# A change to a kernel

A Trainium2 kernel in Tile. Each change is traced through the code before it is run; then its result is given, and at the end why.

## The inputs

From the reference program:

~~~python
D_MODEL = 1024
BATCH = 1
SEQ = 128
DEPTH = 2
DEC_BATCH = 1
DEC_SEQ = 512
PAST_LEN = 128
GRID_W = 64
HEAD_DIM = 64
N_EVEN = (DEPTH + 1) // 2
N_ODD = DEPTH // 2
H_A = 8
Q_RANK = 256
KV_RANK = 128
NOPE_A = 64
ROPE_A = 32
V_A = 64
QK_A = NOPE_A + ROPE_A
H_B = 8
NA_ROWS = 8
NA_COLS = 16
H_C = 8
KV_C = 2
H_D = 8
KV_D = 2
SWA_HALF = 128
QBLOCK = 128
ROPE_THETA = 10000.0
EPS = 1e-6
NEG_INF = -1e30
EVEN_SPLITS = (Q_RANK, KV_RANK, ROPE_A, H_A * V_A, H_B * HEAD_DIM, H_B * HEAD_DIM, H_B * HEAD_DIM, H_B * HEAD_DIM)
EVEN_IN = sum(EVEN_SPLITS)
EVEN_MIX = H_A * V_A + H_B * HEAD_DIM
ODD_SPLITS = (H_C * HEAD_DIM, KV_C * HEAD_DIM, KV_C * HEAD_DIM, H_C * HEAD_DIM, H_D * HEAD_DIM, KV_D * HEAD_DIM, KV_D * HEAD_DIM, H_D * HEAD_DIM)
ODD_IN = sum(ODD_SPLITS)
ODD_MIX = H_C * HEAD_DIM + H_D * HEAD_DIM
kernel_name = 'hybrid_diffusion_prefix_trunk_step'
~~~

The reference program's inputs, by name, type and shape:

~~~text
x_prompt: float32 [1, 128, 1024]
x_sample: float32 [1, 512, 1024]
cache_mla_ckv: float32 [1, 1, 128, 128]
cache_mla_krope: float32 [1, 1, 128, 32]
cache_na_k: float32 [1, 1, 8, 128, 64]
cache_na_v: float32 [1, 1, 8, 128, 64]
cache_gqa_k: float32 [1, 1, 2, 128, 64]
cache_gqa_v: float32 [1, 1, 2, 128, 64]
cache_swa_k: float32 [1, 1, 2, 128, 64]
cache_swa_v: float32 [1, 1, 2, 128, 64]
c: float32 [1, 1024]
c_ctx: float32 [1024]
norm_g: float32 [2, 1024]
w_mod: float32 [2, 1024, 3072]
b_mod: float32 [2, 3072]
w_in_even: float32 [1, 1024, 2976]
mla_qa_g: float32 [1, 256]
w_q_up: float32 [1, 256, 768]
mla_kva_g: float32 [1, 128]
w_kv_up: float32 [1, 128, 1024]
mla_q_g: float32 [1, 96]
mla_k_g: float32 [1, 96]
na_q_g: float32 [1, 64]
na_k_g: float32 [1, 64]
na_rpb: float32 [1, 8, 15, 31]
w_out_even: float32 [1, 1024, 1024]
w_in_odd: float32 [1, 1024, 2560]
gqa_q_g: float32 [1, 64]
gqa_k_g: float32 [1, 64]
swa_q_g: float32 [1, 64]
swa_k_g: float32 [1, 64]
swa_sink: float32 [1, 8]
w_out_odd: float32 [1, 1024, 1024]
~~~

## The kernel

This version passes the check below. Parts that the changes do not touch are left out, as marked.

~~~python
from contextlib import ExitStack
import numpy as np
import concourse.bass as bass
import concourse.tile as tile
from concourse import mybir
from concourse._compat import with_exitstack
F32 = mybir.dt.float32
F32R = mybir.dt.float32r
AF = mybir.ActivationFunctionType
OP = mybir.AluOpType
AX = mybir.AxisListType
PSUM = bass.MemoryType.PSUM
DRAM = bass.MemoryType.DRAM
D = 1024
EPS = 1e-6
# ... lines 16 to 22 stand in the diff
NGD = 2
NW, NRAW = 9, 4
C_G, C_B, C_NAQ, C_NAK, C_MQ, C_MK, N_COLS = 0, 16, 64, 65, 66, 67, 68
R_QA, R_KVA, R_NAK, R_MQ, R_MK = 0, 256, 384, 512, 576
R_GQ, R_GK, R_SQ, R_SK, R_SINK, N_ROWS = 640, 768, 896, 1024, 1152, 1160
@with_exitstack
def trunk_kernel(ctx: ExitStack, tc: tile.TileContext, a: dict):
    nc = tc.nc
    V, S, G, T = nc.vector, nc.scalar, nc.gpsimd, nc.tensor
    dma = nc.sync.dma_start
    def pool(name, side="left", bufs=1, space=None):
        kw = dict(name=name, bufs=bufs, reuse_waits="tile")
        if space is not None:
            kw["space"] = space
        else:
            kw["side"] = side
        return tc.alloc_tile_pool(**kw)
    psum = pool("psum", space=PSUM)
    def ps_s():
        return psum.tile([128, 2, 512], F32, tag="S", name="ps_s", bufs=2)
    def ps_t():
        return psum.tile([128, 512], F32, tag="T", name="ps_t", bufs=4)
# ... lines 45 to 47 left out
    wp = pool("wp")
# ... lines 49 to 58 left out
    dma(out=cT, in_=a["cT"])
    dma(out=cols, in_=a["cols"])
    dma(out=ident, in_=a["ident"])
    V.memset(sc, 0.0)
    ce = const.tile([128, 8, 2], F32, name="ce")
    S.activation(out=ce, in_=cT, func=AF.Exp, scale=-1.0)
    V.tensor_scalar(out=ce, in0=ce, scalar1=1.0, scalar2=None, op0=OP.add)
    V.reciprocal(out=ce, in_=ce)
    V.tensor_tensor(out=sc[:, :, 0:2], in0=cT, in1=ce, op=OP.mult)
    for l in range(2):
        V.tensor_scalar(out=bs1[:, 8 * l:8 * l + 8], in0=cols[:, C_B + 24 * l + 8:C_B + 24 * l + 16],
                        scalar1=1.0, scalar2=None, op0=OP.add)
    V.tensor_scalar(out=gcol[:, 0:1], in0=cols[:, C_NAQ:C_NAQ + 1], scalar1=-(64 ** -0.5), scalar2=None, op0=OP.mult)
    V.tensor_scalar(out=gcol[:, 1:2], in0=cols[:, C_NAK:C_NAK + 1], scalar1=1.0, scalar2=None, op0=OP.mult)
    V.tensor_scalar(out=gcol[:, 2:3], in0=cols[:, C_MQ:C_MQ + 1], scalar1=-(96 ** -0.5), scalar2=None, op0=OP.mult)
    V.tensor_scalar(out=gcol[:, 3:4], in0=cols[:, C_MK:C_MK + 1], scalar1=1.0, scalar2=None, op0=OP.mult)
    epsc = const.tile([128, 1], F32, name="epsc")
    V.memset(epsc, EPS)
    def rstd(p, ss, n, d, nm, bias=None):
# ... lines 78 to 80 left out
        S.activation(out=y, in_=ss, func=AF.Ln, scale=1.0 / d, bias=epsc if bias is None else bias)
        if bias is None:
            V.tensor_scalar(out=w, in0=ss, scalar1=-0.5 / d, scalar2=-0.5 * EPS, op0=OP.mult, op1=OP.add)
        else:
            V.tensor_scalar(out=w, in0=ss, scalar1=1.0 / d, scalar2=bias, op0=OP.mult, op1=OP.add)
            V.tensor_scalar(out=w, in0=w, scalar1=-0.5, scalar2=None, op0=OP.mult)
        hold["act"] = S.activation(out=y, in_=y, func=AF.Exp, scale=-0.5).ins
# ... lines 88 to 92 left out
        V.scalar_tensor_tensor(out=y, in0=t, scalar=1.5, in1=y, op0=OP.add, op1=OP.mult)
        return y
    def seg(src, off, n, nseg=1, stride=0):
        X = src.shape[1]
        def f(k):
            return bass.AP(tensor=src.tensor, offset=src.offset + k * 128 * X + off,
                           ap=[[X, 128], [stride, nseg], [1, n]])
# ... lines 100 to 111 left out
    for l, w in ((0, a["w_out_even"]), (1, a["w_out_odd"])):
        for hf in range(2):
            chunks["WO%d%d" % (l, hf)] = (seg(w, 512 * hf, 512), 1, 512)
    EARLY = (range(4, 8), range(4))
    LATE = (range(4), range(4, 8))
    def wo_pieces(l):
        return [("WO%d%d" % (l, hf), k) for ks in (EARLY[l], LATE[l]) for hf in range(2) for k in ks]
    pieces = [(c, k) for c in ("BP0", "BP1", "BP2", "BP3", "E0", "GA") for k in range(8)] + wo_pieces(0)
    pieces += [(c, k) for c in ("C1", "GC", "C2", "D1", "GD") for k in range(8)] + wo_pieces(1)
    raws, W = {}, {}
    st = {"load": 0, "conv": 0}
    def load_raw():
# ... lines 124 to 129 left out
        t = wp.tile([128, 512], F32, tag="raw", name="raw", bufs=NRAW)
        dma(out=t[:, 0:ns * n].rearrange("p (s n) -> p s n", s=ns), in_=f(k))
        raws[i] = t
    hold = {}
    def split_w(dst_hi, dst_lo, src, i):
        S.activation(out=dst_hi, in_=src, func=AF.Copy)
        (V if i % 2 else G).tensor_tensor(out=dst_lo, in0=src, in1=f32(dst_hi), op=OP.subtract)
    def after(key, f):
        with tc.issue_after(hold[key]):
            f()
    wextra = []
    def wtile():
# ... lines 142 to 147 left out
        return wp.tile([128, 2, 512], F32R, tag="W", name="W", bufs=NW)
    def conv(odd=None):
# ... lines 150 to 158 left out
        split_w(t[:, 0, 0:w], t[:, 1, 0:w], r[:, 0:w], i if odd is None else odd)
        W[c, k] = t
        load_raw()
    PASS = ((0, 0), (0, 1), (1, 0))
    def wmod_load(p, l, c0s, n, bufs):
        t = p.tile([128, 8, len(c0s) * n], F32, tag="wm", name="wm", bufs=bufs)
        src = a["w_mod"]
        for i, c0 in enumerate(c0s):
            hold["wm"] = dma(out=t[:, :, i * n:(i + 1) * n],
                in_=bass.AP(tensor=src.tensor, offset=src.offset + l * D * 3 * D + c0,
                            ap=[[3 * D, 128], [128 * 3 * D, 8], [1, n]])).ins
        return t
    def matvec(wm, n, out, ps):
        for r in range(2):
            for g in range(4):
                T.matmul(ps[32 * g:32 * g + 32, 0:n], lhsT=sc[:, 4 * r + g, :], rhs=wm[:, 4 * r + g, 0:n],
                         start=(r == 0), stop=(r == 1))
        S.activation(out=out, in_=ps[:, 0:n], func=AF.Copy)
    def mod_cols(p, ms, ps):
        for u in range(2):
            T.transpose(ps[:, 128 * u:128 * u + 128], ms[:, 128 * u:128 * u + 128], ident)
        mc = p.tile([128, 2, 2], F32, tag="mc", name="mc", bufs=2)
        V.tensor_reduce(out=mc, in_=ps[:, 0:256].rearrange("p (u g v) -> p u v g", u=2, g=4)[:, :, 0:2], axis=AX.X, op=OP.add)
        return mc
    def mod_T(l, j, p, ms, ps):
        mc = mod_cols(p, ms, ps)
        V.tensor_scalar(out=modS[:, l, j, :], in0=mc[:, 0], scalar1=bs1[:, 8 * l + j:8 * l + j + 1],
                        scalar2=cols[:, C_G + 8 * l + j:C_G + 8 * l + j + 1], op0=OP.add, op1=OP.mult)
        V.tensor_scalar(out=modB[:, l, j, :], in0=mc[:, 1], scalar1=cols[:, C_B + 24 * l + j:C_B + 24 * l + j + 1],
                        scalar2=None, op0=OP.add)
    def mod_G(l, i, p, ms, ps):
        mc = mod_cols(p, ms, ps)
        for u in range(2):
# ... lines 192 to 199 stand in the diff
                T.transpose(ps[:, 128 * i:128 * i + 128], modG[:, l, 4 * h + i, which:which + 1].to_broadcast([128, 128]),
                            ident)
            copy_ps(gb[:, 512 * h:512 * h + 512], ps)
        return gb
    def xrow(x, t, perm):
        if t == 4:
            return a["x_prompt"]
        src = a["x_sample"]
        if perm:
            return bass.AP(tensor=src.tensor, offset=src.offset + 16 * t * D, ap=[[D, 16], [64 * D, 8], [1, D]])
        return src[128 * t:128 * t + 128, :]
    def norm_rows(p, x):
        j = p.tile([128, 1024], F32, tag="junk", name="junk", bufs=1)
        ss = p.tile([128, 1], F32, tag="nss", name="nss", bufs=2)
        S.activation(out=j, in_=x, func=AF.Square, accum_out=ss)
        r = rstd(p, ss, 1, D, "n")
        V.tensor_scalar(out=x, in0=x, scalar1=r, scalar2=None, op0=OP.mult)
    def h_evac(hT, l, j, n0, n, ps, p, v, mix=False):
        sc_, sh_ = modS[:, l, j, v:v + 1], modB[:, l, j, v:v + 1]
        hi, lo = hT[:, j, 0, n0:n0 + n], hT[:, j, 1, n0:n0 + n]
        hold["h"] = S.activation(out=hi, in_=ps, func=AF.Identity, scale=sc_, bias=sh_).ins
        t = p.tile([128, n], F32, tag="h32_%d" % n, name="h32", bufs=2)
        if mix and j % 2:
            S.activation(out=t, in_=ps, func=AF.Identity, scale=sc_, bias=sh_)
        else:
            V.tensor_scalar(out=t, in0=ps, scalar1=sc_, scalar2=sh_, op0=OP.mult, op1=OP.add)
        (V if mix and j % 2 or l == 0 and j == 7 else G).tensor_tensor(out=lo, in0=t, in1=f32(hi), op=OP.subtract)
    def tok_units(hT, t, c, c0, c1, post, last):
        box = {}
        def unit(k0):
            def f():
                if k0 == 0:
                    box["ps"] = ps_t()
                ps = box["ps"]
                for k in (k0, k0 + 1):
                    for i, (x, y) in enumerate(PASS):
                        T.matmul(ps[:, 0:c1 - c0], lhsT=hT[:, k, x, 128 * t:128 * t + 128],
                                 rhs=W[c, k][:, y, c0:c1], start=(k == 0 and i == 0), stop=(k == 7 and i == 2))
                if last:
                    conv()
                    conv()
                if k0 == 6:
                    post(t, ps)
            return f
        return [(6 * (c1 - c0) / 2.4, unit(k)) for k in (0, 2, 4, 6)]
    def gate_units(hT, c, c0, dst, p, last, bufs=2):
        box = {}
        def unit(hf, k0):
            def f():
                if hf == 0 and k0 == 0:
                    box["g"] = dst()
                if k0 == 0:
                    box["ps"] = ps_t()
                ps, g = box["ps"], box["g"]
                for k in (k0, k0 + 1):
                    for i, (x, y) in enumerate(PASS):
                        T.matmul(ps[:, 0:320], lhsT=W[c, k][:, x, c0:c0 + 128],
                                 rhs=hT[:, k, y, 320 * hf:320 * hf + 320],
                                 start=(k == 0 and i == 0), stop=(k == 7 and i == 2))
                if last and hf == 1:
                    conv()
                    conv()
                if k0 == 6:
                    gs = g[:, 320 * hf:320 * hf + 320]
                    e = p.tile([128, 320], F32, tag="ge", name="ge", bufs=bufs)
                    S.activation(out=e, in_=ps[:, 0:320], func=AF.Exp, scale=-1.0)
                    S.activation(out=e, in_=e, func=AF.Ln, bias=1.0)
                    S.activation(out=e, in_=e, func=AF.Exp, scale=-1.0)
                    V.tensor_tensor(out=gs, in0=ps[:, 0:320], in1=e, op=OP.mult)
            return f
        return [(6 * 320 / 2.4, unit(hf, k)) for hf in range(2) for k in (0, 2, 4, 6)]
    filler = []
    credit = [0.0]
    def fill(ns):
        credit[0] += ns
        while filler and credit[0] > 0:
            c, f = filler.pop(0)
# ... lines 277 to 285 left out
    def copy_ps(out, in_):
        evn[0] += 1
        if evn[0] % 2:
            V.tensor_copy(out, in_)
        else:
            S.activation(out=out, in_=in_, func=AF.Copy)
    def softmax_fin(P, den, n, w):
        V.reciprocal(out=den, in_=den)
        G.tensor_tensor(out=P, in0=P, in1=den[:, :, None].to_broadcast([128, n, w]), op=OP.mult)
# ... lines 295 to 301 left out
    def band_pair(p, Q, KH, KL, Vt, nb, sink, y, g, perm, budget, mid=None, late=False, pre=None):
# ... lines 303 to 306 left out
        def scores(j):
# ... lines 308 to 313 left out
            qs = slice(128 * j, 128 * j + 128)
            for e in range(2):
                T.matmul(s[:, e, 0:w], lhsT=Q[e][:, qs], rhs=KH[e][:, 128 * b0:128 * b1], start=True, stop=False)
            for e in range(2):
                T.matmul(s[:, e, 0:w], lhsT=Q[e][:, qs], rhs=KL[e][:, 128 * b0:128 * b1], start=False, stop=True)
            P = p.tile([128, 2, 512], F32, tag="P", name="P", bufs=3)
            m = p.tile([128, 2], F32, tag="m", name="m", bufs=4)
            den = p.tile([128, 2], F32, tag="den", name="den", bufs=4)
            if j < 4:
                n0 = BANDS[j][3]
                for e in range(2):
                    V.tensor_tensor_reduce(out=P[:, e, 0:w], in0=s[:, e, 0:w], in1=nb[e][:, n0:n0 + w], scale=1.0,
                                           scalar=3e38 if sink is None else sink[e][1], op0=OP.add, op1=OP.min,
                                           accum_out=m[:, e:e + 1])
                src = P
            else:
                V.tensor_reduce(out=m, in_=s[:, :, 0:w], axis=AX.X, op=OP.min)
                if sink is not None:
                    for e in range(2):
                        V.tensor_tensor(out=m[:, e:e + 1], in0=m[:, e:e + 1], in1=sink[e][1], op=OP.min)
                src = s
            for e in range(2):
                S.activation(out=P[:, e, 0:w], in_=src[:, e, 0:w], func=AF.Exp, scale=-1.0, bias=m[:, e:e + 1],
                             accum_out=den[:, e:e + 1])
            if sink is not None:
# ... lines 339 to 341 left out
                V.tensor_tensor(out=den, in0=den, in1=es, op=OP.add)
            if j < 4 and late:
                V.reciprocal(out=den, in_=den)
                G.tensor_copy(out=rden[:, j].rearrange("p (e d) -> p e d", e=2), in_=den[:, :, None].to_broadcast([128, 2, 64]))
# ... lines 346 to 351 left out
            else:
                G.tensor_tensor(out=P[:, :, 0:w], in0=P[:, :, 0:w], in1=den[:, :, None].to_broadcast([128, 2, w]),
                                op=OP.mult)
            Ps[j] = (P, w)
        def transp(j):
            P, w = Ps.pop(j)
            if j == 4:
                ps = ps_t()
                for e in range(2):
                    T.transpose(ps[:, 128 * e:128 * e + 128], P[:, e, 0:128], ident)
                pt = p.tile([128, 256], F32, tag="PTp", name="PTp", bufs=1)
                copy_ps(pt, ps[:, 0:256])
                return pt
            for e in range(2):
                ps = ps_t()
                for b in range(w // 128):
                    T.transpose(ps[:, 128 * b:128 * b + 128], P[:, e, 128 * b:128 * b + 128], ident)
                i0 = BANDS[j][2]
                copy_ps(PT[e].rearrange("p b q -> p (b q)")[:, 128 * i0:128 * i0 + w], ps[:, 0:w])
        def prompt_out(pt):
            ps = ps_t()
            for e in range(2):
                T.matmul(ps[64 * e:64 * e + 64, 0:128], lhsT=Vt("p", e), rhs=pt[:, 128 * e:128 * e + 128],
                         start=True, stop=True)
            V.tensor_tensor(out=y(512, 640), in0=ps[:, 0:128], in1=g[:, 512:640], op=OP.mult)
        def norm_gate():
            ps = ps_t()
            for j in range(4):
                T.transpose(ps[:, 128 * j:128 * j + 128], rden[:, j], ident)
            V.tensor_tensor(out=g[:, 0:512], in0=ps, in1=g[:, 0:512], op=OP.mult)
        def out():
            o = ps_t()
            parts = (("c", 0, 2, 0), ("c", 11, 2, 256), (0, 1, 2, 0), (1, 2, 3, 0), (2, 6, 3, 128), (3, 10, 2, 256))
            for i, (kc, i0, nj, q0) in enumerate(parts):
                for e in range(2):
                    T.matmul(o[64 * e:64 * e + 64, q0:q0 + 128 * nj], lhsT=Vt(kc, e),
                             rhs=PT[e][:, i0:i0 + 3 * (nj - 1) + 1:3, :], start=(i == 0), stop=(i == len(parts) - 1),
# ... lines 389 to 397 left out
        if pre is not None:
# ... lines 399 to 405 left out
        if mid is not None:
# ... lines 407 to 415 left out
    class Full:
        def __init__(self, p, npair, prep, score, Vt, y, gates, g0, perm, budget, tail=None):
            self.__dict__.update(locals())
            self.P, self.PT, self.Pp = {}, {}, {}
        def gate(self, i):
            return self.gates[self.g0 + i]
        def s_step(self, h, t):
# ... lines 423 to 425 left out
            P = p.tile([128, 640], F32, tag="P", name="P", bufs=4)
# ... lines 427 to 434 left out
        def p_step(self, i):
# ... lines 436 to 439 left out
            P = p.tile([128, 2, 128], F32, tag="Pp", name="Pp", bufs=1)
# ... lines 441 to 448 left out
        def t_step(self, h, t):
# ... lines 450 to 453 left out
            P = self.P[h, t]
            ps = ps_t()
            for b in range(4):
                T.transpose(ps[:, 128 * b:128 * b + 128], P[:, 128 * b:128 * b + 128], ident)
            copy_ps(PT[:, 0:4, 128 * t:128 * t + 128], ps.rearrange("p (b q) -> p b q", b=4))
            if t % 2:
                ps = ps_t()
                for u in range(2):
                    T.transpose(ps[:, 128 * u:128 * u + 128], self.P.pop((h, t - 1 + u))[:, 512:640], ident)
                copy_ps(PT[:, 4, 128 * (t - 1):128 * (t + 1)], ps[:, 0:256])
        def pt_step(self, i):
            p = self.p
            P = self.Pp.pop(i)
            ps = ps_t()
            for e in range(2):
                T.transpose(ps[:, 128 * e:128 * e + 128], P[:, e, :], ident)
            pt = p.tile([128, 256], F32, tag="PTp", name="PTp", bufs=1)
            copy_ps(pt, ps[:, 0:256])
            ps = ps_t()
            for e in range(2):
                T.matmul(ps[64 * e:64 * e + 64, 0:128], lhsT=self.Vt(4, 2 * i + e), rhs=pt[:, 128 * e:128 * e + 128],
                         start=True, stop=True)
            V.tensor_tensor(out=self.y[i][:, 512:640], in0=ps[:, 0:128], in1=self.gate(i)[:, 512:640], op=OP.mult)
        def out(self, i):
            o = ps_t()
            for kc in range(5):
                for e in range(2):
                    T.matmul(o[64 * e:64 * e + 64, :], lhsT=self.Vt(kc if kc < 4 else 5, 2 * i + e),
                             rhs=self.PT[2 * i + e][:, kc, :], start=(kc == 0), stop=(kc == 4))
            gate_mul(self.y[i][:, 0:512], o, self.gate(i)[:, 0:512], self.perm)
        def run(self):
# ... lines 485 to 490 left out
            for n in range(len(steps) + LAG):
# ... lines 492 to 500 left out
                if n >= LAG:
# ... lines 502 to 504 left out
                    else:
                        self.t_step(*x)
                        if x[0] % 2 and x[1] == 3:
                            fill(self.budget)
                            if self.tail is not None and x[0] // 2 == self.npair - 1:
                                self.tail()
                            self.out(x[0] // 2)
    def hi_lo(p, hi, lo, src, gain=None):
        if gain is None:
            S.activation(out=hi, in_=src, func=AF.Copy)
            V.tensor_tensor(out=lo, in0=src, in1=f32(hi), op=OP.subtract)
        else:
            S.activation(out=hi, in_=src, func=AF.Copy, scale=gain)
            V.scalar_tensor_tensor(out=lo, in0=src, scalar=gain, in1=f32(hi), op0=OP.mult, op1=OP.subtract)
    def acopy(out, in_, gain=None):
        if gain is None:
# ... lines 521 to 523 left out
    def lo_of(out, src, hi, gain=None):
        if gain is None:
            V.tensor_tensor(out=out, in0=src, in1=f32(hi), op=OP.subtract)
        else:
            V.scalar_tensor_tensor(out=out, in0=src, scalar=gain, in1=f32(hi), op0=OP.mult, op1=OP.subtract)
    def q_stack(Q, e, ps, c0, c1, gain):
        a0, a1 = 64 * e, 64 * e + 64
        b0, b1 = 64 - 64 * e, 128 - 64 * e
        gn = None if gain is None else gain[a0:a1]
        acopy(Q[a0:a1, c0:c1], ps[a0:a1], gn)
        lo_of(Q[b0:b1, c0:c1], ps[a0:a1], Q[a0:a1, c0:c1], gn)
    def k_dup(K, e, dst, src, gain=None):
        a0, a1 = 64 * e, 64 * e + 64
        gn = None if gain is None else gain[a0:a1]
        for h0 in (0, 64):
            acopy(dst(K[h0:h0 + 64]), src[a0:a1], gn)
    def transposes(ps, srcs):
        for i, s in enumerate(srcs):
            w = s.shape[1]
            T.transpose(ps[0:w, 128 * i:128 * i + 128], s, ident)
# ... lines 544 to 547 left out
    yAt = y0.tile([128, 4, 640], F32, name="yAt")
    yBt = yBp.tile([128, 4, 640], F32, name="yBt")
    upraw = yAt.rearrange("p a n -> p (a n)")
    yA = [yAt[:, i, :] for i in range(4)]
    yB = [yBt[:, i, :] for i in range(4)]
# ... lines 553 to 565 left out
    for t in range(5):
        x = sp.tile([128, 1024], F32, name="x%d" % t)
        dma(out=x, in_=xrow(None, t, True))
# ... lines 569 to 579 left out
    def start_h(j, ms):
        pa, pb = ps_t(), ps_t()
        for t in range(4):
            T.transpose(pa[:, 128 * t:128 * t + 128], xs[t][:, 128 * j:128 * j + 128], ident)
        T.transpose(pb[:, 0:128], xs[4][:, 128 * j:128 * j + 128], ident)
# ... lines 585 to 589 left out
    def start_proj(j):
        for i, (x, y) in enumerate(PASS):
            for t in range(5):
                T.matmul(accs[t][:, 0:384], lhsT=hT[:, j, x, 128 * t:128 * t + 128], rhs=W["BP0", j][:, y, 0:384],
                         start=(j == 0 and i == 0), stop=(j == 7 and i == 2), skip_group_check=True)
    def start_proj_last():
        for t in range(5):
            for i, (x, y) in enumerate(PASS):
                T.matmul(accs[t][:, 0:384], lhsT=hT[:, 7, x, 128 * t:128 * t + 128], rhs=W["BP0", 7][:, y, 0:384],
# ... lines 599 to 619 left out
    for e in range(2):
        G.memset(f32(KLB[e])[64 - 64 * e:128 - 64 * e, :], 0.0)
    def brow(t, r0, n):
        dma(out=t, in_=bass.AP(tensor=rows.tensor, offset=rows.offset + r0, ap=[[0, 128], [1, n]]))
    dma(out=naK, in_=a["nakT"])
    dma(out=naV, in_=a["nav"])
    dma(out=maskB, in_=a["maskB"])
# ... lines 627 to 631 left out
    def b_cache(p):
        kn = bp.tile([128, 128], F32, tag="kn", name="kn", bufs=1)
        G.tensor_tensor(out=kn, in0=qk[p][:, 4, 128:256], in1=nakrow, op=OP.mult)
        dma(out=a["new_na_k"][2 * p:2 * p + 2].rearrange("h t d -> t h d"),
            in_=kn.rearrange("t (h d) -> t h d", h=2))
        dma(out=a["new_na_v"][2 * p:2 * p + 2].rearrange("h t d -> t h d"),
            in_=vv[p][:, 4, :].rearrange("t (h d) -> t h d", h=2))
    def b_post(p):
        def f(t, ps):
            S.activation(out=vv[p][:, t, :], in_=ps[:, 256:384], func=AF.Copy)
            q = qk[p][:, t, :]
            V.tensor_copy(q, ps[:, 0:256])
            sq = bp.tile([128, 256], F32, tag="sq", name="sq", bufs=2)
            S.activation(out=sq, in_=q, func=AF.Square)
            ss = bp.tile([128, 4], F32, tag="ss", name="ss", bufs=2)
            V.tensor_reduce(out=ss, in_=sq.rearrange("p (h d) -> p h d", h=4), axis=AX.X, op=OP.add)
            r = rstd(bp, ss, 4, 64, "b")
            qv = q.rearrange("p (h d) -> p h d", h=4)
            G.tensor_tensor(out=qv, in0=qv, in1=r[:, :, None].to_broadcast([128, 4, 64]), op=OP.mult)
            if t == 4:
                b_cache(p)
# ... lines 653 to 679 left out
    def b_bias(p):
        nb = []
        for e in range(2):
            r = bp.tile([128, 384], F32, tag="rpb", name="rpb", bufs=2)
            dma(out=r, in_=a["rpbT"][2 * p + e])
            t = bp.tile([128, 1152], F32, tag="nb", name="nb", bufs=2)
            G.memset(t[:, 256:384], 0.0)
            G.memset(t[:, 768:896], 0.0)
            G.tensor_tensor(out=t[:, 0:256], in0=maskB[:, 0:256], in1=r[:, 0:256], op=OP.subtract)
            G.tensor_tensor(out=t[:, 384:768], in0=maskB[:, 256:640], in1=r, op=OP.subtract)
            G.tensor_tensor(out=t[:, 896:1152], in0=maskB[:, 640:896], in1=r[:, 128:384], op=OP.subtract)
# ... lines 691 to 695 left out
    def e0_post(t, ps):
        j = bp.tile([128, 256], F32, tag="sq", name="sq", bufs=2)
        ss = e0p.tile([128, 2], F32, tag="ess2", name="ess2", bufs=2)
        S.activation(out=j, in_=ps[:, 0:256], func=AF.Square, scale=1.0 / 16, accum_out=ss[:, 0:1])
        S.activation(out=j[:, 0:128], in_=ps[:, 256:384], func=AF.Square, scale=128 ** -0.5, accum_out=ss[:, 1:2])
        S.activation(out=kr[:, t, :], in_=ps[:, 384:416], func=AF.Copy)
        r = rstd(e0p, ss, 2, 1, "l")
        l = e0p.tile([128, 384], F32, tag="lat", name="lat", bufs=5)
        V.scalar_tensor_tensor(out=l[:, 0:256], in0=ps[:, 0:256], scalar=r[:, 0:1], in1=erow[:, 0:256],
                               op0=OP.mult, op1=OP.mult)
        V.scalar_tensor_tensor(out=l[:, 256:384], in0=ps[:, 256:384], scalar=r[:, 1:2], in1=erow[:, 256:384],
                               op0=OP.mult, op1=OP.mult)
        if t == 4:
            dma(out=a["new_mla_ckv"], in_=l[:, 256:384])
            dma(out=a["new_mla_krope"], in_=kr[:, 4, :])
        lats[t] = l
    with tc.issue_after(hold["wm"]):
        brow(erow, R_QA, 384)
        dma(out=kr[:, 5, :], in_=a["krope_c"])
        dma(out=upraw[:, 0:1024], in_=a["w_kv_up"])
        for k in range(2):
            dma(out=upraw[:, 1024 + 768 * k:1792 + 768 * k], in_=a["w_q_up"][128 * k:128 * k + 128, :])
# ... lines 718 to 721 left out
    for z, t0, n in groups:
        S.activation(out=sq0[:, t0:t0 + n], in_=z[:, :, 0:256], func=AF.Square)
        V.tensor_reduce(out=ss0[:, 4 * t0:4 * (t0 + n)], in_=sq0[:, t0:t0 + n].rearrange("p t (h d) -> p (t h) d", d=64),
                        axis=AX.X, op=OP.add)
    r0 = rstd(bp, ss0, 20, 64, "b0")
    hold0 = hold["act"]
    for z, t0, n in groups:
        holdn = V.tensor_tensor(out=qk[0][:, t0:t0 + n].rearrange("p t (h d) -> p t h d", d=64),
                        in0=z[:, :, 0:256].rearrange("p t (h d) -> p t h d", d=64),
                        in1=r0[:, 4 * t0:4 * (t0 + n)].rearrange("p (t h) -> p t h", h=4)[:, :, :, None].to_broadcast([128, n, 4, 64]),
                        op=OP.mult).ins
    for z, t0, n in groups:
        S.activation(out=vv[0][:, t0:t0 + n], in_=z[:, :, 256:384], func=AF.Copy)
    b_cache(0)
    for p in range(4):
# ... lines 737 to 746 left out
        if p < 3:
            b_new(p + 1)
            for t in range(5):
                filler.extend(tok_units(hT, t, "BP%d" % (p + 1), 0, 384, b_post(p + 1), False))
        else:
            for t in range(5):
                filler.extend(tok_units(hT, t, "E0", 0, 416, e0_post, t == 4))
# ... lines 754 to 761 left out
    at = pool("at")
# ... lines 763 to 773 left out
    dma(out=ropeE, in_=a["ropeE"])
    brow(krow, R_MQ, 128)
    dma(out=ckT, in_=a["ckvT"])
    for i in range(4):
        base, r0 = ropeE[:, i % 2], (i // 2) * 64 + (i % 2) * 32
        G.tensor_tensor(out=tabs[:, i], in0=base, in1=krow[:, None, r0:r0 + 32].to_broadcast([128, 5, 32]), op=OP.mult)
# ... lines 780 to 784 left out
    def e_rope_k(t):
        j = ep.tile([128, 32], F32, tag="kj", name="kj", bufs=2)
        S.activation(out=j, in_=kr[:, t, :], func=AF.Square, accum_out=krs[:, t:t + 1])
        V.tensor_scalar(out=krs[:, t:t + 1], in0=krs[:, t:t + 1], scalar1=1.0 / 96, scalar2=EPS, op0=OP.mult, op1=OP.add)
        rot = ep.tile([128, 32], F32, tag="rot", name="rot", bufs=2)
        tt = min(t, 4)
        V.tensor_tensor(out=rot, in0=kr[:, t, :], in1=tabs[:, 2, tt, :], op=OP.mult)
        if t < 4:
# ... lines 793 to 795 left out
            V.tensor_tensor(out=rot, in0=rot, in1=m2, op=OP.add)
        return rot
    def e_kv(t, lhs):
        ps = ps_s()
        for u in range(2):
            for i, (x, y) in enumerate(PASS):
                hold["mm"] = T.matmul(ps[:, u, :], lhsT=lhs(x), rhs=wkv[:, y, 512 * u:512 * u + 512], start=(i == 0),
                                      stop=(i == 2)).ins
# ... lines 804 to 806 left out
        S.activation(out=Av[:, t], in_=pv[:, :, 64:128], func=AF.Copy)
        sq = ep.tile([128, 8, 96], F32, tag="esq", name="esq", bufs=1)
        S.activation(out=sq[:, :, 0:64], in_=pv[:, :, 0:64], func=AF.Square)
        ss = ep.tile([128, 8], F32, tag="ess", name="ess", bufs=2)
        V.tensor_reduce(out=ss, in_=sq[:, :, 0:64], axis=AX.X, op=OP.add)
        r = rstd(ep, ss, 8, 96, "k", krs[:, t:t + 1])
        rb = r[:, :, None]
        G.tensor_tensor(out=Ak[:, t, :, 0:64], in0=Ak[:, t, :, 0:64], in1=rb.to_broadcast([128, 8, 64]), op=OP.mult)
        G.tensor_tensor(out=Ak[:, t, :, 64:96], in0=rot[:, None, :].to_broadcast([128, 8, 32]),
                        in1=rb.to_broadcast([128, 8, 32]), op=OP.mult)
    def e_q(t, LT):
        ps = ps_s()
        for u in range(2):
            n = 0
            for k in range(2):
                for x, y in PASS:
                    T.matmul(ps[:, u, 0:384], lhsT=LT[:, x, 128 * k:128 * k + 128],
# ... lines 824 to 827 left out
        S.activation(out=sq.rearrange("p (u h) d -> p u (h d)", u=2), in_=pq, func=AF.Square)
        S.activation(out=Aq[:, t].rearrange("p (u h) d -> p u (h d)", u=2), in_=pq, func=AF.Copy)
        ss = ep.tile([128, 8], F32, tag="ess", name="ess", bufs=2)
        V.tensor_reduce(out=ss, in_=sq, axis=AX.X, op=OP.add)
        r = rstd(ep, ss, 8, 96, "q")
        V.tensor_tensor(out=Aq[:, t], in0=Aq[:, t], in1=r[:, :, None].to_broadcast([128, 8, 96]), op=OP.mult)
        x = Aq[:, t, :, 64:96]
        cg = tabs[:, 0, t, None, :].to_broadcast([128, 8, 32])
        if t == 4:
            G.tensor_tensor(out=x, in0=x, in1=cg, op=OP.mult)
# ... lines 838 to 840 left out
        G.tensor_tensor(out=m1, in0=x, in1=cg, op=OP.mult)
        for i in range(2):
            G.tensor_tensor(out=m2[:, :, 16 * i:16 * i + 16], in0=Aq[:, t, :, 80 - 16 * i:96 - 16 * i],
                            in1=tabs[:, 1, t, None, 16 * i:16 * i + 16].to_broadcast([128, 8, 16]), op=OP.mult)
        V.tensor_tensor(out=x, in0=m1, in1=m2, op=OP.add)
    def e_up(t):
        l = lats.pop(t)
        ps = ps_t()
# ... lines 849 to 853 left out
    for i in range(3):
        filler.extend(gate_units(hT, "GA", 128 * i, new_gA, ep, False, 1))
    e_kv(5, lambda x: ck2[:, x, :])
    for t in range(5):
        e_up(t)
        fill(EFILL)
    drain()
    tail = gate_units(hT, "GA", 384, new_gA, ep, False, 1)
    after("mm", lambda: emit(tail))
    after("act", lambda: [conv() for _ in range(8)])
    ep.release()
    e0p.release()
    hp.release()
    ap = pool("ap")
    partd = pool("partd", space=DRAM)
    parts = [partd.tile([640, 1024], F32, name="part%d" % l) for l in range(2)]
    def split_y(p, yt, src, t, i):
        r = S.activation(out=yt[:, :, 0, :], in_=src[:, :, 128 * t:128 * t + 128], func=AF.Copy).ins
# ... lines 872 to 901 stand in the diff
    yts = {}
    def mod_units(p, l, what):
        out = []
        for i in range(4 if what == "gate" else 8):
            box = {}
            def ld(i=i, box=box):
                if what == "gate":
                    box["wm"] = wmod_load(p, l, (2048 + 256 * i,), 256, 2)
                else:
                    box["wm"] = wmod_load(p, l, (1024 + 128 * i, 128 * i), 128, 2)
            def mv(i=i, box=box):
                box["ms"] = p.tile([128, 256], F32, tag="ms", name="ms", bufs=2)
                matvec(box["wm"], 256, box["ms"], ps_t())
            def tr(i=i, box=box):
                (mod_G if what == "gate" else mod_T)(l, i, p, box["ms"], ps_t())
            out.append((ld, mv, tr))
# ... lines 918 to 921 left out
    for i, (ld, mv, tr) in enumerate(mods):
        def f(i=i, mv=mv):
            mv()
            if i + 2 < len(mods):
                mods[i + 2][0]()
        filler += [(1000, f), (250, tr)]
# ... lines 928 to 933 left out
        transposes(p1, [Ak[:, t, h, :] for t in range(4)])
        hi_lo(ap, H[:, 0:512], L[:, 0:512], p1[0:96], gmk[0:96])
        transposes(p2, [Aq[:, t, h, :] for t in range(4)])
        hi_lo(ap, H[:, 768:1280], L[:, 768:1280], p2[0:96], gmq[0:96])
        p3 = ps_t()
        transposes(p3, [Ak[:, 5, h, :], Ak[:, 4, h, :], Aq[:, 4, h, :]])
        hi_lo(ap, H[:, 512:768], L[:, 512:768], p3[0:96, 0:256], gmk[0:96])
        hi_lo(ap, H[:, 1280:1408], L[:, 1280:1408], p3[0:96, 256:384], gmq[0:96])
        AK[h] = (H, L)
    def a_score(h, t, s):
        t_ = AK[h]
        if t == 4:
            for i, (x, y) in enumerate(PASS):
                T.matmul(s, lhsT=t_[x][:, 1280:1408], rhs=t_[y][:, 640:768], start=(i == 0), stop=(i == 2))
            return
        for i, (x, y) in enumerate(PASS):
# ... lines 950 to 980 stand in the diff
        load(1)
        split(1)
        if l:
            for t in range(2, 5):
                load(t)
        start()
        for t in range(5):
            if l and 0 < t < 4:
                split(t + 1)
            if not l and 0 <= t < 3:
                split(t + 2)
            if t < 3 and not l:
                load(t + 2)
            for hf in range(2):
                ps = ps_t()
                for i, k in enumerate(LATE[l]):
                    for j, (u, v) in enumerate(PASS):
                        T.matmul(ps, lhsT=ysp[t][:, i, u, :], rhs=W["WO%d%d" % (l, hf), k][:, v, :],
                                 start=(i == 0 and j == 0), stop=(i == 3 and j == 2))
# ... lines 1000 to 1006 stand in the diff
                V.tensor_tensor(out=xres[t][:, cs], in0=xres[t][:, cs], in1=tmp, op=OP.add)
                half(t, hf, xres[t])
            done(t, xres[t])
    ap.release()
    at.release()
    ga.release()
    yBp.release()
    ldp = pool("ld", side="right")
    cp1 = pool("cp1")
    hp = pool("hT1")
    hT1 = hp.tile([128, 8, 2, 640], F32R, name="hT1")
    x1d = pool("x1d", space=DRAM)
    x1 = x1d.tile([640, 1024], F32, name="x1")
    wxc = pool("wxc")
    wextra.append((wxc, "Wc", 7))
    op = pool("op")
    ropeO = cp1.tile([128, 2, 5, 64], F32, name="ropeO")
    orow = cp1.tile([128, 520], F32, name="orow")
    nsink = cp1.tile([128, 8], F32, name="nsink")
    qscale = cp1.tile([128, 1], F32, name="qscale")
    kvC = cp1.tile([128, 5, 256], F32, name="kvC")
    V.memset(qscale, -(64 ** -0.5))
    gC, gD = [], []
    def new_g(lst):
        def f():
            lst.append(cp.tile([128, 640], F32, tag="g", name="g", bufs=4))
# ... lines 1033 to 1043 stand in the diff
        def tb(u, c0, c1):
            return tab[:, u, t, None, c0:c1].to_broadcast([128, n, c1 - c0])
        V.tensor_tensor(out=m1, in0=x, in1=tb(0, 0, 64), op=OP.mult)
        if t < 4:
            for i in range(2):
                V.tensor_tensor(out=m2[:, :, 32 * i:32 * i + 32], in0=x[:, :, 32 - 32 * i:64 - 32 * i],
                                in1=tb(1, 32 * i, 32 * i + 32), op=OP.mult)
    def norm_rope(t, ps, parts):
        n = sum(x[0] for x in parts)
        sq = cp1.tile([128, 6, 64], F32, tag="sq", name="sq", bufs=1)
        m1 = cp1.tile([128, 6, 64], F32, tag="m1", name="m1", bufs=1)
        m2 = cp1.tile([128, 6, 64], F32, tag="m2", name="m2", bufs=1)
        S.activation(out=sq[:, 0:n], in_=heads(ps[:, 0:64 * n]), func=AF.Square)
        h = 0
        for k, tab, _ in parts:
            rope_o(m1[:, h:h + k], m2[:, h:h + k], heads(ps[:, 64 * h:64 * (h + k)]), k, t, tab)
            h += k
        ss = cp1.tile([128, 8], F32, tag="ss", name="ss", bufs=2)
        V.tensor_reduce(out=ss[:, 0:n], in_=sq[:, 0:n], axis=AX.X, op=OP.add)
        r = rstd(cp1, ss[:, 0:n], n, 64, "o%d" % n)
        if t < 4:
            G.tensor_tensor(out=m1[:, 0:n], in0=m1[:, 0:n], in1=m2[:, 0:n], op=OP.add)
        h = 0
        for k, _, dst in parts:
            (G if k == 4 else V).tensor_tensor(out=dst, in0=m1[:, h:h + k],
                                               in1=r[:, h:h + k, None].to_broadcast([128, k, 64]), op=OP.mult)
# ... lines 1070 to 1074 left out
    def kv_out(kv, kname, vname):
        for nm, c0 in ((kname, 0), (vname, 128)):
            dma(out=a[nm].rearrange("h t d -> t h d"), in_=heads(kv[:, 4, c0:c0 + 128]))
    def cpost(qdst, kv, gq, gk, names):
        def f(t, ps):
            acopy(kv[:, t, 128:256], ps[:, 384:512])
            norm_rope(t, ps, ((4, otabs[gq], heads(qdst[:, t, :])), (2, otabs[gk], heads(kv[:, t, 0:128]))))
            if t == 4:
                kv_out(kv, *names)
        return f
    def dpost(dsts):
        def f(t, ps):
            for i, d in enumerate(dsts):
                norm_rope(t, ps[:, 256 * i:256 * i + 256], ((4, otabs[2], heads(d[:, t, :])),))
        return f
    def q_prep(src, i):
        Q = [cp.tile([128, 640], F32R, tag="Q", name="Q", bufs=4) for _ in range(2)]
        pq, pp = ps_t(), ps_t()
        transposes(pq, [src[:, t, 128 * i:128 * i + 128] for t in range(4)])
        transposes(pp, [src[:, 4, 128 * i:128 * i + 128]])
# ... lines 1095 to 1098 left out
    def k_prep(kv, ctx_k, front):
        KH = [cp.tile([128, 896], F32R, tag="KH", name="KH", bufs=2) for _ in range(2)]
        KL = [cp.tile([128, 896], F32R, tag="KL", name="KL", bufs=2) for _ in range(2)]
        pk, pp = ps_t(), ps_t()
        transposes(pk, [kv[:, t, 0:128] for t in range(4)])
        transposes(pp, [kv[:, 4, 0:128]])
        for e in range(2):
            h0, h1 = 64 * e, 64 * e + 64
            for src, c0, n in ((pk, 128, 512), (pp[:, 0:128], 768, 128), (ctx_k, 640, 128), (ctx_k, 0, 128)):
                if c0 == 0 and not front:
                    continue
                k_dup(KH[e], e, lambda z: z[:, c0:c0 + n], src)
                for b in (0, 64):
                    lo_of(KL[e][b:b + 64, c0:c0 + n], src[h0:h1], KH[e][h0:h1, c0:c0 + n])
        return KH, KL
    qc = [new_qt(cp1, 2), new_qt(cp1, 2)]
    xns = {}
# ... lines 1116 to 1123 stand in the diff
                      op.tile([128, 2], F32, tag="nss2", name="nss2", bufs=2))
        cs = slice(512 * hf, 512 * hf + 512)
        r = S.activation(out=xns[t][0][:, cs], in_=x[:, cs], func=AF.Square, accum_out=xns[t][1][:, hf:hf + 1])
        if (t, hf) == (0, 1):
            hold["sq"] = r.ins
            after("sq", lambda: [conv(1) for _ in range(3)])
    def l1_norm(t, x):
        dma(out=x1[128 * t:128 * t + 128, :], in_=x)
        xn, ss2 = xns.pop(t)
        ss = op.tile([128, 1], F32, tag="nss", name="nss", bufs=2)
        V.tensor_tensor(out=ss, in0=ss2[:, 0:1], in1=ss2[:, 1:2], op=OP.add)
        r = rstd(op, ss, 1, D, "n")
        hold["xn"] = V.tensor_scalar(out=xn, in0=x, scalar1=r, scalar2=None, op0=OP.mult).ins
        if t == 0:
# ... lines 1138 to 1143 stand in the diff
        v = int(t == 4)
        for q in range(2):
            ps = ps_t()
            for i in range(4):
                j = 4 * q + i
                T.transpose(ps[:, 128 * i:128 * i + 128], xn[:, 128 * j:128 * j + 128], ident)
            for i in range(4):
                h_evac(hT1, 1, 4 * q + i, 128 * t, 128, ps[:, 128 * i:128 * i + 128], op, v, True)
    pend = []
    def l1_c1(t):
        emit(tok_units(hT1, t, "C1", 0, 512, cpost(qc[0], kvC, 0, 1, ("new_gqa_k", "new_gqa_v")), False))
    def l1_done(t, x):
        l1_norm(t, x)
        if len(pend) > 2:
# ... lines 1158 to 1164 stand in the diff
    after("h", lambda: [conv() for _ in range(8)])
    l1_c1(3)
    l1_c1(4)
    ldp.release()
    op.release()
    cp = pool("cp", side="right")
    yCt = yAt
    ctxk = cp.tile([128, 2, 128], F32, name="ctxk")
    ctxv = cp.tile([128, 2, 128], F32, name="ctxv")
    kvD = cp.tile([128, 5, 256], F32, name="kvD")
    dma(out=ctxk[:, 0, :], in_=a["gkT"])
    dma(out=ctxk[:, 1, :], in_=a["skT"])
    dma(out=ctxv[:, 0, :], in_=a["gv"])
    dma(out=ctxv[:, 1, :], in_=a["sv"])
    conv()
    wxc.release()
    for i in range(4):
        filler.extend(gate_units(hT1, "GC", 128 * i, new_g(gC), cp, i == 3))
    tables(3)
    for t in range(5):
        filler.extend(tok_units(hT1, t, "C2", 0, 512, cpost(qc[1], kvD, 0, 3, ("new_swa_k", "new_swa_v")), t == 4))
# ... lines 1186 to 1190 left out
    def c_score(h, t, s):
        kvh, q = h // 4, Qc[h]
        qs = slice(128 * t, 128 * t + 128)
        if t == 4:
            T.matmul(s, lhsT=q[:, qs], rhs=KHc[kvh][:, 768:896], start=True, stop=False)
            T.matmul(s, lhsT=q[:, qs], rhs=KLc[kvh][:, 768:896], start=False, stop=True)
            return
        for u in range(2):
            T.matmul(s[:, u, 0:320], lhsT=q[:, qs], rhs=KHc[kvh][:, 128 + 320 * u:448 + 320 * u], start=True, stop=False)
        for u in range(2):
            T.matmul(s[:, u, 0:320], lhsT=q[:, qs], rhs=KLc[kvh][:, 128 + 320 * u:448 + 320 * u], start=False, stop=True)
# ... lines 1202 to 1214 left out
    tables(2)
    qd = [new_qt(cp, 1), new_qt(cp1, 2)]
    for t in range(5):
        filler.extend(tok_units(hT1, t, "D1", 0, 512, dpost(qd), t == 4))
    for i in range(NGD):
        filler.extend(gate_units(hT1, "GD", 128 * i, new_g(gD), cp, False))
    kd = []
    c_half(1, BUDC1, lambda: kd.extend(k_prep(kvD, ctxk[:, 1, :], True)))
# ... lines 1223 to 1225 left out
    dma(out=maskD, in_=a["maskD"])
# ... lines 1227 to 1230 left out
    filler.extend(gu)
    yd = []
    def d_start():
# ... lines 1234 to 1239 left out
        yd.extend((y1d.tile([128, 4, 640], F32, name="yDt"), dp, y1d, wx2))
        for _ in range(3):
            conv()
        filler.extend(part_units(1, yCt, dp))
    for p in range(4):
# ... lines 1245 to 1252 left out
        sink = [(orow[:, 512 + 2 * p + e:513 + 2 * p + e], nsink[:, 2 * p + e:2 * p + e + 1]) for e in range(2)]
# ... lines 1254 to 1263 left out
    def l1_out(t, hf, x):
        cs = slice(512 * hf, 512 * hf + 512)
        dma(out=a["y_prompt"][:, cs] if t == 4 else a["y_sample"][128 * t:128 * t + 128, cs], in_=x[:, cs])
    out_proj(1, yDt, op, lambda t: x1[128 * t:128 * t + 128, :], lambda: None, l1_out, lambda t, x: None)
# ... lines 1268 to 1274 left out
def _constants():
# ... lines 1276 to 1292 left out
    out["ropeE"], out["ropeO"] = rope(32, True), rope(64, False)
# ... lines 1294 to 1296 left out
    for j, k0, n in ((3, 32, 256), (1, 0, 384), (0, 0, 256)):
        qc = 16 * j + q // 8
        kc = k0 + np.arange(n) // 8
        cs = np.clip(qc - 8, 0, 48)[:, None]
        mb.append((kc[None] >= cs) & (kc[None] < cs + 16))
# ... lines 1302 to 1307 left out
def kernel(**inputs):
# ... lines 1309 to 1323 left out
    cols = [i["norm_g"].reshape(16, 128).T, i["b_mod"].reshape(48, 128).T]
# ... lines 1325 to 1336 left out
    A["ckvT"] = i["cache_mla_ckv"][0, 0].T
# ... lines 1338 to 1360 left out
~~~

## The check

Each version is built for the chip and then run in the instruction-level simulator with its race detector on. The run must end, and the outputs must be finite and agree with the reference within bounds. A version can fail by a data race, a semaphore race, a deadlock, NaN or inf, wrong values, a read of memory that it has not written, or a refusal by the build. The simulator fills memory that was never written with NaN and refuses most reads of bytes that still belong to an earlier tile. Tile gives a tile its slot at its first write; tiles of one tag take their slots in the order in which the code first writes them, while other ready work may be reordered; a deadlock over slots is found when the kernel is built.

## Change 1, to the kernel above

~~~diff
--- before.py
+++ after.py
@@ -16,7 +16,7 @@
 BIG = 1e30
 BB = (2900, 2950, 2600, 2950)
 EFILL = 3750
-BUDA = 1040
+BUDA = 1150
 CF0, CF1 = 6000, 3250
 BUDC0, BUDC1 = 2000, 1900
 BUDD0, BUDD = 950, 1100
@@ -192,8 +192,8 @@
             j = 2 * i + u
             V.tensor_scalar(out=modG[:, l, j, :], in0=mc[:, u],
                             scalar1=cols[:, C_B + 24 * l + 16 + j:C_B + 24 * l + 17 + j], scalar2=None, op0=OP.add)
-    def gate_rows(l, p, which):
-        gb = p.tile([128, 1024], F32, name="gb%d" % which)
+    def gate_rows(l, p, which, tag=None):
+        gb = p.tile([128, 1024], F32, tag=tag or "gb%d" % which, name="gb%d" % which, bufs=1)
         for h in range(2):
             ps = ps_t()
             for i in range(4):
@@ -872,30 +872,42 @@
         (V if i % 2 else G).tensor_tensor(out=yt[:, :, 1, :], in0=src[:, :, 128 * t:128 * t + 128],
                                           in1=f32(yt[:, :, 0, :]), op=OP.subtract)
         return r
-    def part_units(l, src, p):
+    def part_units(l, src, p, gates=None, xin=None):
         out = []
+        def split(t):
+            yts[l, t] = p.tile([128, 4, 2, 128], F32R, tag="ytp", name="ytp", bufs=2 if gates is None else 1)
+            split_y(p, yts[l, t], src, t, t)
         for t in range(5):
             for hf in range(2):
                 box = {}
                 def unit(u, t=t, hf=hf, box=box):
                     def f():
+                        rows_, cs = slice(128 * t, 128 * t + 128), slice(512 * hf, 512 * hf + 512)
                         if u == 0:
-                            if hf == 0:
-                                yts[t] = p.tile([128, 4, 2, 128], F32R, tag="ytp", name="ytp", bufs=2)
-                                split_y(p, yts[t], src, t, t)
+                            if hf == 0 and (l, t) not in yts:
+                                split(t)
+                            if gates is not None:
+                                box["x"] = p.tile([128, 512], F32, tag="xb", name="xb", bufs=1)
+                                dma(out=box["x"], in_=xin(t)[:, cs])
                             box["ps"] = ps_t()
                         ps = box["ps"]
                         for i in (2 * u, 2 * u + 1):
                             k = EARLY[l][i]
                             for j, (x, y) in enumerate(PASS):
-                                T.matmul(ps, lhsT=yts[t][:, i, x, :], rhs=W["WO%d%d" % (l, hf), k][:, y, :],
+                                T.matmul(ps, lhsT=yts[l, t][:, i, x, :], rhs=W["WO%d%d" % (l, hf), k][:, y, :],
                                          start=(i == 0 and j == 0), stop=(i == 3 and j == 2))
                             if t == 4:
                                 conv()
                         if u == 1:
                             c = p.tile([128, 512], F32, tag="part", name="part", bufs=2)
-                            copy_ps(c, ps)
-                            dma(out=parts[l][128 * t:128 * t + 128, 512 * hf:512 * hf + 512], in_=c)
+                            if gates is None:
+                                copy_ps(c, ps)
+                            else:
+                                V.tensor_tensor(out=c, in0=ps, in1=gates[int(t == 4)][:, cs], op=OP.mult)
+                                G.tensor_tensor(out=c, in0=c, in1=box["x"], op=OP.add)
+                                if hf == 1 and t < 4:
+                                    split(t + 1)
+                            dma(out=parts[l][rows_, cs], in_=c)
                     return f
                 out += [(1280, unit(0)), (1280, unit(1))]
         return out
@@ -950,31 +962,42 @@
             for u in range(2):
                 T.matmul(s[:, u, 0:320], lhsT=t_[x][:, 768 + 128 * t:896 + 128 * t], rhs=t_[y][:, 320 * u:320 * u + 320],
                          start=(i == 0), stop=(i == 2))
-    pu = part_units(0, yBt, ap)
-    mix = filler[:]
+    gA_rows = {}
+    def gate_unit(v):
+        def f():
+            gA_rows[v] = gate_rows(0, ap, v, "gb")
+        return (900, f)
+    pu = part_units(0, yBt, ap, gA_rows, lambda t: xrow(None, t, False))
+    pu = [gate_unit(0)] + pu[:16] + [gate_unit(1)] + pu[16:]
+    mix = filler[8:]
+    lead = filler[:8]
     filler.clear()
+    for i in range(4):
+        filler.extend([(BUDA, lambda: None)] + lead[2 * i:2 * i + 2])
     while mix or pu:
-        filler.extend(mix[:1] + pu[:1] + mix[1:2])
-        del mix[:2], pu[:1]
+        filler.extend(mix[:1] + pu[:1] + mix[1:2] + pu[1:2])
+        del mix[:2], pu[:2]
     Full(ap, 4, a_prep, a_score, lambda kc, h: Av[:, kc, h, :], yA, gA, 0, True, BUDA).run()
     drain()
     def out_proj(l, src, p, xin, start, half, done):
         ysp, xres, pres, gbs = {}, {}, {}, []
         def split(t):
             ysp[t] = p.tile([128, 4, 2, 128], F32R, tag="yt", name="yt", bufs=2 if l else 3)
-            split_y(p, ysp[t], src, t, t + 1)
+            split_y(p, ysp[t], src, t, t + 1 if l else 1)
         def load(t):
             q = ldp if l or t % 2 == 0 else p
             x = q.tile([128, 1024], F32, tag="xres", name="xres", bufs=5 if l else 1)
-            dma(out=x, in_=xin(t))
+            dma(out=x, in_=xin(t) if l else parts[l][128 * t:128 * t + 128, :])
             xres[t] = x
+            if not l:
+                return
             x = q.tile([128, 1024], F32, tag="pres", name="pres", bufs=5 if l else 1)
             dma(out=x, in_=parts[l][128 * t:128 * t + 128, :])
             pres[t] = x
             if t == 0:
                 return
             G.tensor_tensor(out=x, in0=x, in1=gbs[int(t == 4)], op=OP.mult)
-            hold["x"] = G.tensor_tensor(out=xres[t], in0=xres[t], in1=x, op=OP.add).ins
+            G.tensor_tensor(out=xres[t], in0=xres[t], in1=x, op=OP.add)
         load(0)
         gbs.extend(gate_rows(l, p, v) for v in range(2))
         split(0)
@@ -1000,7 +1023,7 @@
                 cs = slice(512 * hf, 512 * hf + 512)
                 tmp = p.tile([128, 512], F32, tag="otmp", name="otmp", bufs=1)
                 src_ = ps
-                if t == 0:
+                if t == 0 and l:
                     V.tensor_tensor(out=tmp, in0=ps, in1=pres[t][:, cs], op=OP.add)
                     src_ = tmp
                 V.tensor_tensor(out=tmp, in0=src_, in1=gbs[int(t == 4)][:, cs], op=OP.mult)
@@ -1033,11 +1056,11 @@
             return lst[-1]
         return f
     otabs = {}
-    def tables(i):
+    def tables(i, eng=G):
         t = cp1.tile([128, 2, 5, 64], F32, tag="tab%d" % (i % 2), name="tab", bufs=1)
         for u in range(2):
             r0 = 128 * i + 64 * u
-            G.tensor_tensor(out=t[:, u], in0=ropeO[:, u], in1=orow[:, None, r0:r0 + 64].to_broadcast([128, 5, 64]),
+            eng.tensor_tensor(out=t[:, u], in0=ropeO[:, u], in1=orow[:, None, r0:r0 + 64].to_broadcast([128, 5, 64]),
                             op=OP.mult)
         otabs[i] = t
     def rope_o(m1, m2, x, n, t, tab):
@@ -1116,8 +1139,6 @@
     def l1_start():
         dma(out=ropeO, in_=a["ropeO"])
         brow(orow, R_GQ, 520)
-        V.tensor_scalar(out=nsink, in0=orow[:, 512:520], scalar1=-1.0, scalar2=None, op0=OP.mult)
-        after("x", lambda: [tables(i) for i in range(2)])
     def l1_half(t, hf, x):
         if hf == 0:
             xns[t] = (op.tile([128, 1024], F32, tag="xn", name="xn", bufs=3),
@@ -1138,6 +1159,12 @@
             with tc.issue_after(hold["xn"]), tc.issue_after(hold["act"]):
                 for _ in range(4):
                     conv(1)
+        if t == 1:
+            def rows_():
+                V.tensor_scalar(out=nsink, in0=orow[:, 512:520], scalar1=-1.0, scalar2=None, op0=OP.mult)
+                for i in range(2):
+                    tables(i, V)
+            after("xn", rows_)
         pend.append((t, xn))
     def l1_h():
         t, xn = pend.pop(0)
@@ -1158,7 +1185,7 @@
             l1_h()
         if t > 2:
             l1_c1(t - 3)
-    out_proj(0, yAt, op, lambda t: xrow(None, t, False), l1_start, l1_half, l1_done)
+    out_proj(0, yAt, op, None, l1_start, l1_half, l1_done)
     l1_h()
     l1_c1(2)
     l1_h()
~~~

### Trace

1. Hunks in order.
 - `BUDA` goes 1040 to 1150, a filler credit.
 - `gate_rows` gains a `tag`, `bufs=1`.
 - `part_units` gains `gates`, `xin`, tag `xb` (one buffer), `ytp` 2 to 1 when gated, keys `yts[l, t]`, and a multiply and add before the store to `parts[l]`.
 - The filler mix is rebuilt with `gate_unit` and `lead`.
 - `out_proj` for layer 0 loads `parts[0]` straight into `xres`, skips `pres`, and splits with index 1.
 - The `pres` add at t = 0 becomes layer 1 only, and `hold["x"]` goes.
 - `tables` takes an engine. `nsink` and tables 0 and 1 move from `l1_start` to `l1_norm` at t = 1.
 - The layer 0 `xin` becomes None.

2. Is the layer 0 arithmetic still the same sum? Before, for t >= 1, `xres` became x + part*gate, then gained ps*gate. For t = 0, ps + part was multiplied by the gate and added to x. Now `parts` receives part*gate (`in1=gates[int(t == 4)][:, cs]`) plus `box["x"]`, and `out_proj` adds `ps*gbs[int(t == 4)]`. With `if t == 0 and l:`, no layer 0 trip touches `pres`, which is no longer filled there. The x rows come from `xrow(None, t, False)`, the same function that layer 0's `out_proj` was given, so row order agrees. Both halves use `cs = 512*hf`, matching the WO half and the slice stored. The value is the same up to fp32 rounding order.

3. Does layer 1 survive the shared edits? `gates` is None there, so `copy_ps(c, ps)` runs, and every t finds `(1, t) not in yts` at hf 0 and splits with two buffers. The old key t would have collided with layer 0 under the new test; `(l, t)` prevents that. `gA_rows` is an empty dict when `part_units(0, ...)` is called, but the tests are `gates is not None`, so the gated branch is taken. `t + 1 if l else 1` parses as (t+1) if l, else 1. In layer 0, `xin(t) if l else parts...` never calls None.

4. Are the gates present when read? `pu` holds 5*2*2 = 20 units, four per t. `pu[:16]` is t = 0..3, which reads gate 0; `pu[16:]` is t = 4, which reads gate 1. `gate_unit(0)` precedes the first group and `gate_unit(1)` the second. Both share slot "gb". Gate 1's first write is coded after t = 3, hf 1, the last multiply that reads gate 0, so Tile's release of gate 0 depends on nothing later, and no cycle forms.

5. Is `modG[:, 0]` written before `gate_unit(0)`? Filler was drained before this section and the GA tail was emitted directly. Each mod adds two entries, `(1000, f), (250, tr)`. Four gate mods make eight entries, two j's each, covering j = 0..7. `lead = filler[:8]` takes exactly the first four mods and places them ahead of everything in `pu`. Whether those four are layer 0's gate mods depends on lines 918-921, which are left out. The count of eight fits a gate group (a T group would be 16 entries). No printed line contradicts it.

6. Does the interleave lose or repeat entries? Each trip extends by `mix[:1] + pu[:1] + mix[1:2] + pu[1:2]` and then deletes two from each list. Trip one gives mix0, gate 0, mix1, t0 hf0 u0. Trip two gives mix2, u1, mix3, hf1 u0. When one list empties, its slices are empty. Order within `pu` and within mix is kept. The added `(BUDA, lambda: None)` entries only consume credit.

7. Can PSUM tag T deadlock? `box["ps"]` lives from u0 to u1, with one mix unit between while mix lasts, plus whatever attention steps fall there. Each intervening `ps_t` is drained by copies that do not depend on u1. `gate_rows` takes two in turn, each emptied by `copy_ps`. One long holder plus transient tiles fit four slots, as slots come from a free pool.

8. `ytp` with one buffer: at t = 0, u0 calls `split(0)`. At hf 1, u1 the six matmuls of i = 2 and six of i = 3 are issued first, then `split(1)` is called. The tile's first write waits for matmuls already ahead of it. At t = 3 it splits 4; at t = 4 `t < 4` stops it. Closed.

9. `xb` with one buffer: written by DMA at u0, read by the Pool add at u1, and the next u0's DMA is coded after that add. `part` rotates over two tiles, each read by a DMA. The DMA storing c depends on the Pool add through Tile. VectorE reads one PSUM input and one SBUF input, writing SBUF. Pool's operands are both SBUF, which the Trainium skill's page "PSUM — Partial Sum Buffer" requires, as GpSimd may not touch PSUM.

10. Is `parts[0]` complete before `out_proj` loads it? `drain()` emits all fillers before `out_proj` is defined, so all ten stores precede the loads in code. The tile is a DRAM pool tile, so Tile orders the read behind both half stores by completion semaphore. The Trainium skill's "DMA: Bandwidth & Descriptors" says queue position alone would not do.

11. `xres` in layer 0 has one buffer per pool: tiles 0, 2, 4 in `ldp`, 1 and 3 in `p`. `load(2)` is coded at t = 0, before tile 0's last readers. Does that hang? Its slot comes at its first write, which must follow tile 0's release; tile 0's readers need ps, `gbs[0]` and the DMA to `x1`, none of which need tile 2, and ready work may go past the waiting load. The removed `pres` loads and Pool operations only shorten this chain.

12. `hold["x"]` vanished; its one printed user, `after("x", ...)`, is gone too. The replacement `after("xn", rows_)` runs at t = 1, right after `hold["xn"]` is set to that trip's VectorE instruction, and `rows_` issues only VectorE work, so the edge is on its own engine. `orow` and `ropeO` are loaded in `l1_start`, earlier in code.

13. Are `otabs[0]` and `otabs[1]` defined at first use? `l1_done` calls `l1_c1(t - 3)` only when `t > 2`, so `cpost`'s inner f evaluates `otabs[gq]` first at t = 3, after t = 1. `nsink` is used from the D section. The VectorE table products have two SBUF inputs starting at partition 0, so the held-quadrant hang in "VectorE: DVE Perf Modes" does not arise.

14. Space in `ap`: `gb` adds 4096 bytes, `xb` 2048, and `ytp` gives back 4*2*128*4 = 4096, a net 2 KiB per partition. The total cannot be formed from the printed lines. `op` and `ld` shrink by a `pres` tile each.

15. Weighing: no printed line yields a failure. The riskiest new access is `gate_rows(0, ap, 0, "gb")` reading `modG[:, 0]` inside the filler stream; `lead = filler[:8]`, placed ahead of `pu`, closes it if the left-out mod list begins with layer 0's gates. The remaining doubts are that list and the 2 KiB growth. The forecast is a pass.

Verdict before the run: it passes the check (chance of passing: 83 in 100).

### Result

The version passed the check. It also gave the right result on a Trainium2 chip.

## Why change 1 passed

A near version deadlocked:

~~~text
DeadlockException: Deadlock detected!
Tile raw_3520 (needed by I-3521, InstDMACopy from kernel.py::131) is waiting for a slot of tag 'raw' (without tag= or offset=, a tile's tag is its name) of pool 'wp' (bufs=4); all of that tag's slots are held by raw_3500, raw_3505, raw_3510, raw_3515.
Tile ytp_4169 (needed by I-4170, InstActivation from kernel.py::871) is waiting for a slot of tag 'ytp' (without tag= or offset=, a tile's tag is its name) of pool 'ap' (bufs=1); all of that tag's slots are held by ytp_3968.
[cut]
~~~

From that version to this one:

~~~diff
--- before.py
+++ after.py
@@ -876,6 +876,6 @@
         out = []
         def split(t):
-            yts[t] = p.tile([128, 4, 2, 128], F32R, tag="ytp", name="ytp", bufs=2 if gates is None else 1)
-            split_y(p, yts[t], src, t, t)
+            yts[l, t] = p.tile([128, 4, 2, 128], F32R, tag="ytp", name="ytp", bufs=2 if gates is None else 1)
+            split_y(p, yts[l, t], src, t, t)
         for t in range(5):
             for hf in range(2):
@@ -885,5 +885,5 @@
                         rows_, cs = slice(128 * t, 128 * t + 128), slice(512 * hf, 512 * hf + 512)
                         if u == 0:
-                            if hf == 0 and t not in yts:
+                            if hf == 0 and (l, t) not in yts:
                                 split(t)
                             if gates is not None:
@@ -895,5 +895,5 @@
                             k = EARLY[l][i]
                             for j, (x, y) in enumerate(PASS):
-                                T.matmul(ps, lhsT=yts[t][:, i, x, :], rhs=W["WO%d%d" % (l, hf), k][:, y, :],
+                                T.matmul(ps, lhsT=yts[l, t][:, i, x, :], rhs=W["WO%d%d" % (l, hf), k][:, y, :],
                                          start=(i == 0 and j == 0), stop=(i == 3 and j == 2))
                             if t == 4:
@@ -1140,5 +1140,4 @@
         dma(out=ropeO, in_=a["ropeO"])
         brow(orow, R_GQ, 520)
-        V.tensor_scalar(out=nsink, in0=orow[:, 512:520], scalar1=-1.0, scalar2=None, op0=OP.mult)
     def l1_half(t, hf, x):
         if hf == 0:
@@ -1162,6 +1161,9 @@
                     conv(1)
         if t == 1:
-            for i in range(2):
-                tables(i, V)
+            def rows_():
+                V.tensor_scalar(out=nsink, in0=orow[:, 512:520], scalar1=-1.0, scalar2=None, op0=OP.mult)
+                for i in range(2):
+                    tables(i, V)
+            after("xn", rows_)
         pend.append((t, xn))
     def l1_h():
~~~

The easiest place to break was the tile dictionary `yts`, shared by both `part_units` calls. The old code split at every `hf == 0`. The change adds a guard, because a gated layer pre-splits the next tile with `split(t + 1)`. With `(l, t) not in yts` the layer 1 call finds no layer 0 key, so it makes its own tiles in `dp`.

The near version tested `t not in yts`. Layer 0 had already filled keys 0 to 4, so layer 1 never split, and its matmuls read layer 0's `ap` tiles through `yts[t]`. A tile's release depends on all its accessors, so each layer 0 tile's release also waited for matmuls of layer 1. With `bufs=1` the next tile could not get the slot. The message says so: `ytp_4169` waits for tag 'ytp' of pool 'ap', held by `ytp_3968`. These are likely t = 1 and t = 0. The `raw` wait is likely downstream: later `conv` calls are stuck behind work that cannot proceed.

The rule comes from the code and the message, with Tile's release rule. The other lines that differ, which move `nsink` and put the tables under `after("xn", rows_)`, touch neither `yts` nor tag 'ytp'. The original kernel also keyed by t, but its unconditional split at `hf == 0` overwrote the old entry before any layer 1 read.

The trace in hindsight. Step 3 decided it: it found that a key of t alone would collide and that `(l, t)` prevents it, though it did not follow the collision to the held slot.

Step 8 is false in "the six matmuls of i = 2 and six of i = 3": `PASS` has three entries, so three each, six in the unit. Its conclusion about `split(1)` stands.

Step 5 rested on the left-out mod list and said so; step 14 left the space total open. The pass settles both for this version: the outputs were finite and agreed with the reference, and the build found space. Step 7's slot argument is partly a guess, since intervening units were not all printed; no deadlock arose.

To carry over. When a change replaces an unconditional tile creation with a "not yet in the dictionary" test, check that the key separates every call sharing the dictionary. A stale hit adds late readers that hold the old tile's slot.
